# Expert-phase accumulator zeroing: the dedicated semaphore is folded into the chunk counters e_a and e_lo

A Trainium2 kernel in raw Bass, reviewed for correctness before it was run.

## The reference

~~~python
import math
import jax
import jax.numpy as jnp
from jax import lax
import numpy as np
D_MODEL = 1024
BATCH = 1
SEQ = 256
DEPTH = 2
GRID_W = 64
CTX_LEN = 256
N_EVEN = (DEPTH + 1) // 2
N_ODD = DEPTH // 2
EPS = 1e-6
N_MOD = 6
GROUP_DIM = 64
HY_WIDTH = 3 * D_MODEL // 4
FN_WIDTH = D_MODEL - HY_WIDTH
FN_GROUPS = FN_WIDTH // GROUP_DIM
EVEN_IN = 3 * HY_WIDTH + FN_WIDTH
HY_EMB_DIM = 33
HY_FILTER_HIDDEN = 64
HY_DECAY_TARGET = 1e-2
HY_FAST_DECAY_PCT = 0.3
HY_SLOW_DECAY_PCT = 1.5
D_FF = ((8 * D_MODEL // 3 + 255) // 256) * 256
HEAD_DIM = 64
N_Q_HEADS = (D_MODEL // 2) // HEAD_DIM
N_KV_HEADS = 2
Q_PER_KV = N_Q_HEADS // N_KV_HEADS
ATT_WIDTH = N_Q_HEADS * HEAD_DIM
KV_WIDTH = N_KV_HEADS * HEAD_DIM
SC_WIDTH = D_MODEL - ATT_WIDTH
ODD_IN = ATT_WIDTH + 2 * KV_WIDTH + 3 * SC_WIDTH
WINDOW = 128
BLOCK = 128
ROPE_BASE = 10000.0
N_EXPERTS = 8
TOP_K = 2
D_FF_EXPERT = 7 * D_MODEL // 2
NEG_INF = -1e30
kernel_name = "hybrid_hyena_fnet_shortconv_swa_moe_dit"
def rms_norm(x, g):
    xf = x.astype(jnp.float32)
    y = xf * lax.rsqrt(jnp.mean(xf * xf, axis=-1, keepdims=True) + EPS)
    return (y * g.astype(jnp.float32)).astype(x.dtype)
def ada_params(cond, w, b):
    m = jax.nn.silu(cond) @ w + b
    return jnp.split(m[..., None, :], N_MOD, axis=-1)
def modulate(x, g, shift, scale):
    return rms_norm(x, g) * (1 + scale) + shift
def short_conv(u, w):
    L = u.shape[1]
    up = jnp.pad(u, ((0, 0), (1, 1), (0, 0)))
    return up[:, :L] * w[0] + up[:, 1:L + 1] * w[1] + up[:, 2:] * w[2]
def swiglu(h, wg, wu, wd):
    return (jax.nn.silu(h @ wg) * (h @ wu)) @ wd
def hyena_kernel(L, w1, b1, freq, w2, b2, w3):
    f32 = jnp.float32
    t = jnp.linspace(0.0, 1.0, L, dtype=f32)[:, None]
    bands = (HY_EMB_DIM - 1) // 2
    ang = (2.0 * math.pi / L) * jnp.arange(L, dtype=f32)[:, None] * jnp.linspace(1e-4, bands - 1, bands, dtype=f32)[None, :]
    z = jnp.concatenate([t, jnp.cos(ang), -jnp.sin(ang)], axis=-1)
    fr = freq.astype(f32)
    h = jnp.sin(fr * (z @ w1.astype(f32) + b1.astype(f32)))
    h = jnp.sin(fr * (h @ w2.astype(f32) + b2.astype(f32)))
    h = h @ w3.astype(f32)
    max_decay = math.log(HY_DECAY_TARGET) / HY_FAST_DECAY_PCT
    min_decay = math.log(HY_DECAY_TARGET) / HY_SLOW_DECAY_PCT
    deltas = jnp.abs(jnp.linspace(min_decay, max_decay, HY_WIDTH, dtype=f32))
    decay = jnp.exp(-t * deltas[None, :])
    h_fwd = h[:, :HY_WIDTH] * decay
    h_bwd = h[1:, HY_WIDTH:] * decay[1:]
    l1 = jnp.sum(jnp.abs(h_fwd), axis=0) + jnp.sum(jnp.abs(h_bwd), axis=0)
    kern = jnp.concatenate([h_fwd, jnp.zeros((1, HY_WIDTH), f32), h_bwd[::-1]], axis=0)
    return kern / l1
def fft_conv_bidir(u, kern):
    L = u.shape[1]
    n = 2 * L
    u_f = jnp.fft.rfft(u.astype(jnp.float32), n=n, axis=1)
    k_f = jnp.fft.rfft(kern, n=n, axis=0)
    return jnp.fft.irfft(u_f * k_f[None], n=n, axis=1)[:, :L]
def hyena_mix(p, short_w, w1, b1, freq, w2, b2, w3, skip):
    L = p.shape[1]
    p = short_conv(p, short_w)
    x0, x1, v = jnp.split(p, 3, axis=-1)
    u = v * x1
    kern = hyena_kernel(L, w1, b1, freq, w2, b2, w3)
    y = fft_conv_bidir(u, kern).astype(u.dtype) + u * skip
    return x0 * y
def fourier_mix(f):
    B, L, _ = f.shape
    fg = f.astype(jnp.float32).reshape(B, L, FN_GROUPS, GROUP_DIM)
    y = jnp.fft.fft2(fg, axes=(1, 3), norm="ortho").real
    return y.reshape(B, L, FN_WIDTH).astype(f.dtype)
def axial_rope(x, rows, cols):
    half = HEAD_DIM // 2
    quarter = half // 2
    inv_freq = ROPE_BASE ** (-jnp.arange(quarter, dtype=jnp.float32) / quarter)
    xf = x.astype(jnp.float32)
    def rotate(xa, pos):
        ang = pos.astype(jnp.float32)[:, None] * inv_freq[None, :]
        cos = jnp.cos(ang)[None, :, None, :]
        sin = jnp.sin(ang)[None, :, None, :]
        a1, a2 = xa[..., :quarter], xa[..., quarter:]
        return jnp.concatenate([a1 * cos - a2 * sin, a2 * cos + a1 * sin], axis=-1)
    out = jnp.concatenate([rotate(xf[..., :half], rows), rotate(xf[..., half:], cols)], axis=-1)
    return out.astype(x.dtype)
def window_attention(q, k, v, kc, vc, sink):
    B, L = q.shape[0], q.shape[1]
    n_blocks = L // BLOCK
    qg = q.reshape(B, L, N_KV_HEADS, Q_PER_KV, HEAD_DIM)
    kp = jnp.pad(k, ((0, 0), (BLOCK, BLOCK), (0, 0), (0, 0)))
    vp = jnp.pad(v, ((0, 0), (BLOCK, BLOCK), (0, 0), (0, 0)))
    scale = HEAD_DIM ** -0.5
    a_idx = jnp.arange(BLOCK)[:, None]
    b_idx = jnp.arange(3 * BLOCK)[None, :]
    band = jnp.abs(b_idx - BLOCK - a_idx) <= WINDOW
    sink_l = sink.astype(jnp.float32).reshape(1, N_KV_HEADS, Q_PER_KV, 1, 1)
    n_ctx = kc.shape[1]
    def attend_block(i):
        start = i * BLOCK
        qb = lax.dynamic_slice_in_dim(qg, start, BLOCK, axis=1)
        kb = lax.dynamic_slice_in_dim(kp, start, 3 * BLOCK, axis=1)
        vb = lax.dynamic_slice_in_dim(vp, start, 3 * BLOCK, axis=1)
        kpos = start - BLOCK + jnp.arange(3 * BLOCK)
        mask = band & ((kpos >= 0) & (kpos < L))[None, :]
        s_loc = jnp.einsum("bqhgd,bshd->bhgqs", qb, kb).astype(jnp.float32) * scale
        s_loc = jnp.where(mask, s_loc, NEG_INF)
        s_ctx = jnp.einsum("bqhgd,bchd->bhgqc", qb, kc).astype(jnp.float32) * scale
        s_sink = jnp.broadcast_to(sink_l, (B, N_KV_HEADS, Q_PER_KV, BLOCK, 1))
        p = jax.nn.softmax(jnp.concatenate([s_loc, s_ctx, s_sink], axis=-1), axis=-1)
        p_loc = p[..., :3 * BLOCK].astype(v.dtype)
        p_ctx = p[..., 3 * BLOCK:3 * BLOCK + n_ctx].astype(v.dtype)
        return jnp.einsum("bhgqs,bshd->bqhgd", p_loc, vb) + jnp.einsum("bhgqc,bchd->bqhgd", p_ctx, vc)
    out = lax.map(attend_block, jnp.arange(n_blocks))
    return jnp.moveaxis(out, 0, 1).reshape(B, L, ATT_WIDTH)
def context_attention(qc, kc, vc, sink):
    B, C = qc.shape[0], qc.shape[1]
    qg = qc.reshape(B, C, N_KV_HEADS, Q_PER_KV, HEAD_DIM)
    s = jnp.einsum("bqhgd,bshd->bhgqs", qg, kc).astype(jnp.float32) * HEAD_DIM ** -0.5
    s_sink = jnp.broadcast_to(sink.astype(jnp.float32).reshape(1, N_KV_HEADS, Q_PER_KV, 1, 1), (B, N_KV_HEADS, Q_PER_KV, C, 1))
    p = jax.nn.softmax(jnp.concatenate([s, s_sink], axis=-1), axis=-1)[..., :C].astype(vc.dtype)
    return jnp.einsum("bhgqs,bshd->bqhgd", p, vc).reshape(B, C, ATT_WIDTH)
def short_gated_conv_mix(s, conv_w):
    gate_b, gate_c, hx = jnp.split(s, 3, axis=-1)
    return gate_b * short_conv(gate_c * hx, conv_w)
def moe_swiglu(h, router_w, router_b, wg, wu, wd):
    logits = (h @ router_w + router_b).astype(jnp.float32)
    top_val, top_idx = lax.top_k(logits, TOP_K)
    gates = jax.nn.softmax(top_val, axis=-1)
    combine = jnp.einsum("blk,blke->ble", gates, jax.nn.one_hot(top_idx, N_EXPERTS, dtype=jnp.float32)).astype(h.dtype)
    out = jnp.zeros_like(h)
    for e in range(N_EXPERTS):
        out = out + combine[..., e:e + 1] * swiglu(h, wg[e], wu[e], wd[e])
    return out
def even_layer(x, ctx, mod_x, mod_c, norm1, norm2, w_in, hy_short, hy_w1, hy_b1, hy_freq, hy_w2, hy_b2, hy_w3, hy_skip, w_out, ffn_wg, ffn_wu, ffn_wd):
    def run(s, mod):
        sh1, sc1, g1, sh2, sc2, g2 = mod
        p = modulate(s, norm1, sh1, sc1) @ w_in
        y_h = hyena_mix(p[..., :3 * HY_WIDTH], hy_short, hy_w1, hy_b1, hy_freq, hy_w2, hy_b2, hy_w3, hy_skip)
        y_f = fourier_mix(p[..., 3 * HY_WIDTH:])
        s = s + g1 * (jnp.concatenate([y_h, y_f], axis=-1) @ w_out)
        return s + g2 * swiglu(modulate(s, norm2, sh2, sc2), ffn_wg, ffn_wu, ffn_wd)
    x_new = run(x, mod_x)
    ctx_new = run(ctx, mod_c) if mod_c is not None else None
    return x_new, ctx_new
def odd_layer(x, ctx, mod_x, mod_c, rows, cols, need_ctx, norm1, norm2, w_in, q_norm, k_norm, sink, sc_conv, w_out, router_w, router_b, moe_wg, moe_wu, moe_wd):
    B, L, _ = x.shape
    n_ctx = ctx.shape[1]
    csh1, csc1, cg1, csh2, csc2, cg2 = mod_c
    hc = modulate(ctx, norm1, csh1, csc1)
    if need_ctx:
        pc = hc @ w_in
        qc, kc, vc, sc_c = jnp.split(pc, [ATT_WIDTH, ATT_WIDTH + KV_WIDTH, ATT_WIDTH + 2 * KV_WIDTH], axis=-1)
    else:
        kvc = hc @ w_in[:, ATT_WIDTH:ATT_WIDTH + 2 * KV_WIDTH]
        kc, vc = jnp.split(kvc, 2, axis=-1)
    kc = rms_norm(kc.reshape(B, n_ctx, N_KV_HEADS, HEAD_DIM), k_norm)
    vc = vc.reshape(B, n_ctx, N_KV_HEADS, HEAD_DIM)
    sh1, sc1, g1, sh2, sc2, g2 = mod_x
    p = modulate(x, norm1, sh1, sc1) @ w_in
    q, k, v, s = jnp.split(p, [ATT_WIDTH, ATT_WIDTH + KV_WIDTH, ATT_WIDTH + 2 * KV_WIDTH], axis=-1)
    q = axial_rope(rms_norm(q.reshape(B, L, N_Q_HEADS, HEAD_DIM), q_norm), rows, cols)
    k = axial_rope(rms_norm(k.reshape(B, L, N_KV_HEADS, HEAD_DIM), k_norm), rows, cols)
    v = v.reshape(B, L, N_KV_HEADS, HEAD_DIM)
    y_att = window_attention(q, k, v, kc, vc, sink)
    y_sc = short_gated_conv_mix(s, sc_conv)
    x = x + g1 * (jnp.concatenate([y_att, y_sc], axis=-1) @ w_out)
    x = x + g2 * moe_swiglu(modulate(x, norm2, sh2, sc2), router_w, router_b, moe_wg, moe_wu, moe_wd)
    if need_ctx:
        qc = rms_norm(qc.reshape(B, n_ctx, N_Q_HEADS, HEAD_DIM), q_norm)
        yc = jnp.concatenate([context_attention(qc, kc, vc, sink), short_gated_conv_mix(sc_c, sc_conv)], axis=-1) @ w_out
        ctx = ctx + cg1 * yc
        ctx = ctx + cg2 * moe_swiglu(modulate(ctx, norm2, csh2, csc2), router_w, router_b, moe_wg, moe_wu, moe_wd)
    else:
        ctx = None
    return x, ctx
def setup_inputs(seed: int = 0) -> dict:
    key = jax.random.key(seed)
    ks = iter(jax.random.split(key, 48))
    f32 = jnp.float32
    D = D_MODEL
    NE, NO = N_EVEN, N_ODD
    def nrm(shape, scale):
        return jax.random.normal(next(ks), shape, f32) * scale
    def gain(shape):
        return 1.0 + nrm(shape, 0.02)
    return {
        "x": nrm((BATCH, SEQ, D), 1.0),
        "c": nrm((BATCH, D), 1.0),
        "ctx": nrm((BATCH, CTX_LEN, D), 1.0),
        "c_ctx": nrm((D,), 1.0),
        "e_ada_w": nrm((NE, D, N_MOD * D), D ** -0.5),
        "e_ada_b": nrm((NE, N_MOD * D), 0.02),
        "e_norm1": gain((NE, D)),
        "e_norm2": gain((NE, D)),
        "e_w_in": nrm((NE, D, EVEN_IN), D ** -0.5),
        "e_hy_short": nrm((NE, 3, 3 * HY_WIDTH), 3 ** -0.5),
        "e_hy_w1": nrm((NE, HY_EMB_DIM, HY_FILTER_HIDDEN), HY_EMB_DIM ** -0.5),
        "e_hy_b1": nrm((NE, HY_FILTER_HIDDEN), 0.02),
        "e_hy_freq": gain((NE, HY_FILTER_HIDDEN)),
        "e_hy_w2": nrm((NE, HY_FILTER_HIDDEN, HY_FILTER_HIDDEN), HY_FILTER_HIDDEN ** -0.5),
        "e_hy_b2": nrm((NE, HY_FILTER_HIDDEN), 0.02),
        "e_hy_w3": nrm((NE, HY_FILTER_HIDDEN, 2 * HY_WIDTH), HY_FILTER_HIDDEN ** -0.5),
        "e_hy_skip": nrm((NE, HY_WIDTH), 1.0),
        "e_w_out": nrm((NE, D, D), D ** -0.5),
        "e_ffn_wg": nrm((NE, D, D_FF), D ** -0.5),
        "e_ffn_wu": nrm((NE, D, D_FF), D ** -0.5),
        "e_ffn_wd": nrm((NE, D_FF, D), D_FF ** -0.5),
        "o_ada_w": nrm((NO, D, N_MOD * D), D ** -0.5),
        "o_ada_b": nrm((NO, N_MOD * D), 0.02),
        "o_norm1": gain((NO, D)),
        "o_norm2": gain((NO, D)),
        "o_w_in": nrm((NO, D, ODD_IN), D ** -0.5),
        "o_q_norm": gain((NO, HEAD_DIM)),
        "o_k_norm": gain((NO, HEAD_DIM)),
        "o_sink": nrm((NO, N_Q_HEADS), 0.5),
        "o_sc_conv": nrm((NO, 3, SC_WIDTH), 3 ** -0.5),
        "o_w_out": nrm((NO, D, D), D ** -0.5),
        "o_router_w": nrm((NO, D, N_EXPERTS), D ** -0.5),
        "o_router_b": nrm((NO, N_EXPERTS), 0.01),
        "o_moe_wg": nrm((NO, N_EXPERTS, D, D_FF_EXPERT), D ** -0.5),
        "o_moe_wu": nrm((NO, N_EXPERTS, D, D_FF_EXPERT), D ** -0.5),
        "o_moe_wd": nrm((NO, N_EXPERTS, D_FF_EXPERT, D), D_FF_EXPERT ** -0.5),
    }
def reference(x, c, ctx, c_ctx,
              e_ada_w, e_ada_b, e_norm1, e_norm2, e_w_in, e_hy_short, e_hy_w1, e_hy_b1, e_hy_freq,
              e_hy_w2, e_hy_b2, e_hy_w3, e_hy_skip, e_w_out, e_ffn_wg, e_ffn_wu, e_ffn_wd,
              o_ada_w, o_ada_b, o_norm1, o_norm2, o_w_in, o_q_norm, o_k_norm, o_sink, o_sc_conv,
              o_w_out, o_router_w, o_router_b, o_moe_wg, o_moe_wu, o_moe_wd):
    L = x.shape[1]
    n_rows = L // GRID_W
    rows = jnp.repeat(jnp.arange(n_rows, dtype=jnp.int32), GRID_W)
    cols = jnp.tile(jnp.arange(GRID_W, dtype=jnp.int32), n_rows)
    for layer in range(DEPTH):
        j = layer // 2
        need_ctx = layer < DEPTH - 1
        if layer % 2 == 0:
            mod_x = ada_params(c, e_ada_w[j], e_ada_b[j])
            mod_c = ada_params(c_ctx, e_ada_w[j], e_ada_b[j]) if need_ctx else None
            x, ctx = even_layer(x, ctx, mod_x, mod_c, e_norm1[j], e_norm2[j], e_w_in[j], e_hy_short[j],
                                e_hy_w1[j], e_hy_b1[j], e_hy_freq[j], e_hy_w2[j], e_hy_b2[j], e_hy_w3[j],
                                e_hy_skip[j], e_w_out[j], e_ffn_wg[j], e_ffn_wu[j], e_ffn_wd[j])
        else:
            mod_x = ada_params(c, o_ada_w[j], o_ada_b[j])
            mod_c = ada_params(c_ctx, o_ada_w[j], o_ada_b[j])
            x, ctx = odd_layer(x, ctx, mod_x, mod_c, rows, cols, need_ctx, o_norm1[j], o_norm2[j], o_w_in[j],
                               o_q_norm[j], o_k_norm[j], o_sink[j], o_sc_conv[j], o_w_out[j],
                               o_router_w[j], o_router_b[j], o_moe_wg[j], o_moe_wu[j], o_moe_wd[j])
    return x
_drawn_inputs = setup_inputs
def setup_inputs(seed=0):
    import zlib
    import numpy as np
    out = dict(_drawn_inputs(seed))
    spreads = {}
    factors = {'e_hy_b1': 8.0,
     'e_hy_freq': 8.0,
     'e_hy_b2': 5.5,
     'o_q_norm': 8.0,
     'o_k_norm': 8.0,
     'o_sink': 8.0,
     'o_router_b': 11.531,
     'o_norm2': 2.771}
    for name, (base, spread) in spreads.items():
        noise = np.random.default_rng([zlib.crc32(name.encode()), seed]).standard_normal(out[name].shape)
        drawn = base * np.exp(spread * noise) if base else spread * noise
        out[name] = jnp.asarray(drawn.astype(out[name].dtype))
    for name, factor in factors.items():
        out[name] = (out[name] * factor).astype(out[name].dtype)
    return out
~~~

## The kernel before

This version passed the check below.

Parts that the change does not touch are left out, as marked.

~~~python
from contextlib import ExitStack
import numpy as np
import concourse.bass as bass
from concourse import mybir
F32 = mybir.dt.float32
F32R = mybir.dt.float32r
I32 = mybir.dt.int32
ACT = mybir.ActivationFunctionType
ALU = mybir.AluOpType
AX = mybir.AxisListType
P = 128
D = 1024
KT = D // P
L = 256
T = 2 * L
EPS = 1e-6
HY = 768
HT = HY // P
HALF = HY // 2
FF_PAIRS = 2816 // 256
NEXP = 8
CHUNK = 512
NCH = 3584 // CHUNK
ROUND_BLOCKS = 6 * NCH
OVER = 3
NTAB = NEXP + OVER + 1
RAW = 6
SPLIT = 3
BLK = 2048
POOL_SLOT = 5
ADA_BLOCKS = 48
WIN, WOUT, FFN = 10, 4, 6 * FF_PAIRS
OWIN, OWOUT = 9, 4
J_WIN = 0
J_WOUT = J_WIN + WIN
J_FFN = J_WOUT + WOUT
J_OWIN = J_FFN + FFN
J_OWOUT = J_OWIN + OWIN
J_MOE = J_OWOUT + OWOUT
WIN_TILES = [18, 19] + [s + 2 * i + a for i in range(3) for s in (6, 12, 0) for a in range(2)]
OWIN_TILES = [4, 5, 0, 1, 2, 3] + [6 + s + i for i in range(4) for s in (4, 8, 0)]
VEC = {}
# ... lines 43 to 50 left out
NVEC = _columns()
HEADS = [h for i in range(4) for h in (i, i + 4)]
ROUND = 1.5 * 2 ** 23
TURN = (6.28125, float(2 * np.pi - 6.28125))
def gate_block(c):
    return 6 * c - 2 if c else 0
def down_block(c):
    return 6 * c + 8 if c < NCH - 1 else ROUND_BLOCKS - 2
class Steps:
    def __init__(self, engine, sem):
# ... lines 61 to 69 left out
def build(nc, a, out):
    ctx = ExitStack()
    with ctx:
        def sb(name, shape, dt=F32, where=ctx):
            return where.enter_context(nc.sbuf_tensor(name, shape, dt))
        def sem(name):
            return ctx.enter_context(nc.semaphore(name))
# ... lines 77 to 199 left out
        ps = [ctx.enter_context(nc.psum_tensor(f"ps{i}", [P, 512], F32)) for i in range(8)]
# ... lines 201 to 231 left out
        n_h = sem("n_h")
        n_hi = sem("n_hi")
        n_ready = sem("n_ready")
        w_ps = sem("w_ps")
        w_mid = sem("w_mid")
        w_free = sem("w_free")
        u_made = sem("u_made")
        ut_ps = sem("ut_ps")
        ut_copy = sem("ut_copy")
        fn_ab = sem("fn_ab")
        fn_abc = sem("fn_abc")
        m_ps = sem("m_ps")
        m_z = sem("m_z")
        m_hi = sem("m_hi")
        m_ready = sem("m_ready")
        x_ps = sem("x_ps")
        x_prod = sem("x_prod")
        x_spec = sem("x_spec")
        skips = sem("skips")
        o_ps = sem("o_ps")
        res_done = sem("res_done")
        ff_silu = sem("ff_silu")
        ff_a = sem("ff_a")
        ff_hi = sem("ff_hi")
        ff_lo = sem("ff_lo")
        ff_d = sem("ff_d")
        ff_added = sem("ff_added")
        q_ps = sem("q_ps")
        q_sq = sem("q_sq")
        q_raw = sem("q_raw")
        q_ms = sem("q_ms")
        q_root = sem("q_root")
        q_n = sem("q_n")
        q_rot = sem("q_rot")
        q_done = sem("q_done")
        v_copy = sem("v_copy")
        v_ps = sem("v_ps")
        v_done = sem("v_done")
        s_gc = sem("s_gc")
        s_hx = sem("s_hx")
        s_y = sem("s_y")
        a_s = sem("a_s")
        a_ctx = sem("a_ctx")
        a_loc = sem("a_loc")
        a_max = sem("a_max")
        a_sink = sem("a_sink")
        a_exp = sem("a_exp")
        a_p = sem("a_p")
        a_t = sem("a_t")
        a_tc = sem("a_tc")
        a_o = sem("a_o")
        r_lg = sem("r_lg")
        r_sub = sem("r_sub")
        r_exp = sem("r_exp")
        r_sel = sem("r_sel")
        r_pos = sem("r_pos")
        r_tab = sem("r_tab")
        t_ps = sem("t_ps")
        t_hi = sem("t_hi")
        t_lo = sem("t_lo")
        misc = sem("misc")
        misc_free = sem("misc_free")
        hot_made = sem("hot_made")
        down_zero = sem("down_zero")
        g_hi = sem("g_hi")
        e_silu = sem("e_silu")
        e_a = sem("e_a")
        e_t = sem("e_t")
        e_hi = sem("e_hi")
        e_lo = sem("e_lo")
        e_yhi = sem("e_yhi")
        e_y = sem("e_y")
        y_done = sem("y_done")
        stored = sem("stored")
        dve_s = sem("dve_s")
        block = ctx.enter_context(nc.Block())
        def oin_free(n):
            if n < 6:
                return (v_copy, 1) if n == 1 else (q_raw, max(n, 1))
            return (s_gc, s_hx, s_y)[(n - 6) % 3], (n - 6) // 3 + 1
        def col(name, i=0, n=1):
            at = VEC[name].start + i
            return vec[:, at:at + n]
        def half(ap):
            return ap.rearrange("p (s t) -> p s t", s=2)
        def split_block(j):
            return whi[:, j % SPLIT, :], wlo[:, j % SPLIT, :]
        @block.sync
        def _(sp):
            def load(slot, uses, src, n=BLK):
                if not (isinstance(uses, int) and uses == 1):
                    sp.wait_ge(raw_free[slot], uses - 1)
                sp.dma_start(raw[:, slot, 0:n], src).then_inc(raw_loaded[slot], 16)
            def at(src, i):
                return src[bass.ds(i, 1)].rearrange("a p n -> p (a n)")
            for s in range(RAW):
                load(s, 1, a["w_ada"][s])
            with sp.Fori(1, ADA_BLOCKS // RAW) as r:
                for s in range(RAW):
                    load(s, r + 1, at(a["w_ada"], r * RAW + s))
            for j in range(WIN):
                load(*block_at(J_WIN + j), a["w_in"][j])
            for j in range(WOUT):
                load(*block_at(J_WOUT + j), a["w_out"][j])
            with sp.Fori(0, FF_PAIRS) as r:
                for s in range(6):
                    load(*block_at(J_FFN + s, r, 6), at(a["w_ffn"], r * 6 + s), BLK // 2)
            for j in range(OWIN):
                load(*block_at(J_OWIN + j), a["w_oin"][j])
            for j in range(OWOUT):
                load(*block_at(J_OWOUT + j), a["w_oout"][j])
            def round_of(r, expert):
                for i in range(ROUND_BLOCKS):
                    load(*block_at(J_MOE + i, r, ROUND_BLOCKS), at(a["w_moe"], expert * ROUND_BLOCKS + i))
            with sp.Fori(0, NEXP) as r:
                round_of(r, r)
            sp.wait_ge(r_tab, 1)
            crowded = sp.value_load(infoi[0:1, 0:1], min_val=0, max_val=OVER)
            with sp.Fori(NEXP, NEXP + OVER) as r:
                with sp.If(r < crowded + NEXP):
                    round_of(r, sp.value_load(infoi[0:1, bass.ds(r - (NEXP - 1), 1)], min_val=0, max_val=NEXP - 1))
            sp.wait_ge(y_done, KT)
            sp.dma_start(out.rearrange("(k p) t -> p k t", p=P), res[:, :, 0:L]).then_inc(stored, 16)
            sp.wait_ge(stored, 16)
        @block.tensor
        def _(pe):
            mm = nc.tensor.matmul
# ... lines 359 to 621 left out
                        m.then_inc(a_o, 1)
            pe.wait_ge(a_ctx, 16)
            pe.wait_ge(a_loc, 16)
            project_out(J_OWOUT, (4, 5, 6, 7, 0, 1, 2, 3), L, (16, (9, 9, 9, 9, 11, 11, 11, 11)))
            pe.wait_ge(res_done, 16 + KT)
            norm_mean(3, ssum, L)
            pe.wait_ge(n_ready, 32)
            pe.wait_ge(c_moe, 64)
            for t in range(2):
                for k in range(KT):
                    m = mm(ps[6][:, t * NEXP:(t + 1) * NEXP], ht[:, k, t * P:(t + 1) * P], rw[:, k, :],
                           start=(k == 0), stop=(k == KT - 1))
            m.then_inc(r_lg, 1)
            for t in range(2):
                for h in range(2):
                    for i in range(4):
                        m = nc.tensor.transpose(ps[2 * t + h][:, i * P:(i + 1) * P],
                                                ht[:, 4 * h + i, t * P:(t + 1) * P], ident[:])
                    m.then_inc(t_ps, 1)
            pe.wait_ge(r_sel, 1)
            mm(ps[7][:, 0:8], tri[:, 0], sel[:, 0], start=True, stop=True)
            mm(ps[7][:, 8:16], tri[:, 1], sel[:, 0], start=True, stop=False)
            mm(ps[7][:, 8:16], tri[:, 0], sel[:, 1], start=False, stop=True)
            mm(ps[7][:, 16:24], tri[:, 1], sel[:, 0], start=True, stop=False)
            mm(ps[7][:, 16:24], tri[:, 1], sel[:, 1], start=False, stop=True).then_inc(r_pos, 1)
            def gather(h, made):
                pe.wait_ge(hot_made, made)
                for kk in range(4):
                    k = 4 * h + kk
                    for i in range(4):
                        src = hklo if i % 2 else hkhi
                        m = mm(ps[7][:, kk * P:(kk + 1) * P], src[:, i // 2, k * P:(k + 1) * P], hot[:, i // 2],
                               start=(i == 0), stop=(i == 3))
                m.then_inc(misc, 1)
            def scatter(q):
                for kk in range(2):
                    k = 2 * q + kk
                    mm(ps[7][:, kk * L:(kk + 1) * L], yhi[:, k * P:(k + 1) * P], hott[:], start=True, stop=False)
                    m = mm(ps[7][:, kk * L:(kk + 1) * L], ylo[:, k * P:(k + 1) * P], hott[:], start=False, stop=True)
                m.then_inc(misc, 1)
            pe.wait_ge(t_lo, 4)
            gather(0, 1)
            pe.wait_ge(misc_free, 1)
            gather(1, 1)
            def round_of(r):
                def block_wait(i):
                    wait_block(J_MOE + i, r, ROUND_BLOCKS)
                    return J_MOE + i
                def rhs(j, at):
                    return whi[:, j % SPLIT, at:at + CHUNK], wlo[:, j % SPLIT, at:at + CHUNK]
                def chunk_in(c, first, bank):
                    for h in range(2):
                        j = block_wait(first + h)
                        for kk in range(4):
                            k = 4 * h + kk
                            w = rhs(j, kk * CHUNK)
                            mm(ps[bank][:], ghi[:, k], w[0], start=(k == 0), stop=False)
                            mm(ps[bank][:], ghi[:, k], w[1], start=False, stop=False)
                            m = mm(ps[bank][:], glo[:, k], w[0], start=False, stop=(k == KT - 1))
                        m.then_inc(used, 1)
                def gate(c):
                    if c == 0:
                        pe.wait_ge(misc_free, 7 * r + 2)
                    pe.wait_ge(e_a, NCH * r + max(c - 1, 0))
                    chunk_in(c, gate_block(c), c % 2)
                def up(c):
                    chunk_in(c, gate_block(c) + 2, 2 + c % 2)
                def turn(c):
                    pe.wait_ge(e_a, NCH * r + c + 1)
                    pe.wait_ge(e_lo, NCH * r + c)
                    for i in range(4):
                        m = nc.tensor.transpose(ps[6][:, i * P:(i + 1) * P], am[:, i * P:(i + 1) * P], ident[:])
                    m.then_inc(e_t, 1)
                def down(c):
                    pe.wait_ge(e_lo, NCH * r + c + 1)
                    if c == 0:
                        pe.wait_ge(e_y, r + 1)
                    for h in range(2):
                        j = block_wait(down_block(c) + h)
                        for i in range(4):
                            f, n = 2 * h + i // 2, i % 2
                            w = rhs(j, (i // 2) * D + n * CHUNK)
                            mm(ps[4 + n][:], athi[:, f], w[0], start=(c == 0 and f == 0), stop=False)
                            mm(ps[4 + n][:], athi[:, f], w[1], start=False, stop=False)
                            m = mm(ps[4 + n][:], atlo[:, f], w[0], start=False, stop=(c == NCH - 1 and f == 3))
                        m.then_inc(used, 1)
                def spare(i):
                    pe.wait_ge(misc_free, 2 + 7 * r + i)
                for c in range(NCH):
                    gate(c)
                    if c:
                        turn(c - 1)
                    up(c)
                    if c == NCH - 1:
                        spare(5)
                        gather(0, r + 2)
                    if c:
                        down(c - 1)
                    if c == 0:
                        pe.wait_ge(e_y, r + 1)
                    if c < 4:
                        spare(c)
                        scatter(c)
                    if c == 4:
                        spare(4)
                        for t in range(2):
                            nc.tensor.transpose(ps[7][:, t * P:(t + 1) * P], hot[:, t].bitcast(F32), ident[:])
                        for t in range(2):
                            m = mm(ps[7][:, 256:257], hot[:, t].bitcast(F32), cw[:, t:t + 1],
                                   start=(t == 0), stop=(t == 1))
                        m.then_inc(misc, 1)
                turn(NCH - 1)
                spare(6)
                gather(1, r + 2)
                down(NCH - 1)
            with pe.Fori(0, NEXP) as r:
                round_of(r)
            crowded = pe.value_load(infoi[0:1, 0:1], min_val=0, max_val=OVER)
            with pe.Fori(NEXP, NEXP + OVER) as r:
                with pe.If(r < crowded + NEXP):
                    round_of(r)
            pe.wait_ge(e_y, crowded + (NEXP + 1))
            for q in range(4):
                pe.wait_ge(misc_free, crowded * 7 + (2 + 7 * NEXP + q))
                scatter(q)
        @block.scalar
        def _(act):
            def copy(dst, src, scale=1.0):
                return nc.scalar.activation(dst, src, ACT.Copy, scale=scale)
            def split(j, turn=0, per=0, n=BLK):
                slot, uses = block_at(j, turn, per)
                act.wait_ge(raw_loaded[slot], uses * 16)
                if per or j >= SPLIT:
                    act.wait_ge(used, turn * per + (j - SPLIT + 1) if per else j - SPLIT + 1)
                copy(whi[:, j % SPLIT, 0:n], raw[:, slot, 0:n]).then_inc(hi_made, 1)
            done = [0]
            def until(j_end):
                while done[0] < j_end:
# ... lines 760 to 781 left out
            def norm_act(n, src, ready, sqb, rs, width, h_free, full=None):
                for d in range(KT):
                    act.wait_ge(*ready(d))
                    if d >= 2:
                        act.wait_ge(n_sum, 7 * n + max(1, d - 2))
                    nc.scalar.activation(sqb[:, d % 2, 0:width], src[:, d, 0:width], ACT.Square).then_inc(n_sq, 1)
                act.wait_ge(n_mean, n + 1)
# ... lines 789 to 864 left out
                if n < 6 or (n - 6) % 3 == 0:
                    act.wait_ge(*((used, J_OWIN + n // 2 + 1) if n % 2 else (q_ps, n // 2 + 1)))
                src = ps[n % 4]
                if n == 0:
                    nc.scalar.activation(qsq[:, 0], src[:], ACT.Square).then_inc(q_sq, 1)
                    copy(qraw[:, 0], src[:]).then_inc(q_raw, 1)
                elif n == 1:
                    copy(vt[:], src[:]).then_inc(v_copy, 1)
                elif n < 6:
                    y, at = n // 2, (n % 2) * L
                    nc.scalar.activation(qsq[:, y, at:at + L], src[:, 0:L], ACT.Square).then_inc(q_sq, 1)
                    copy(qraw[:, y, at:at + L], src[:, 0:L]).then_inc(q_raw, 1)
                elif (n - 6) % 3 == 0:
                    if n > 6:
                        act.wait_ge(s_hx, (n - 6) // 3)
                    copy(gcs[:], src[:, 0:L]).then_inc(s_gc, 1)
                if n == 4:
                    qk_root(0)
                if n == 7:
                    qk_root(1)
                if n == 9:
                    qk_root(2)
            act.wait_ge(used, J_OWOUT)
            act.wait_ge(s_y, 4)
            copy(hhi[:, 4:8, 0:L], ysc[:]).then_inc(m_hi, 1)
            for b in range(2):
                for x in range(8):
                    g = 8 * b + x
                    act.wait_ge(a_s, g + 1)
                    copy(sc[:, x, L:T], ps[x % 4][:, L:T], 0.125).then_inc(a_ctx, 1)
                act.wait_ge(a_max, b + 1)
                nc.scalar.activation(esink[:], esink[:], ACT.Exp).then_inc(a_sink, 1)
                for x in range(8):
                    nc.scalar.activation(sc[:, x], sc[:, x], ACT.Exp, bias=nmax[:, x:x + 1],
                                         accum_out=ssm[:, x:x + 1]).then_inc(a_exp, 1)
                for x in range(8):
                    g = 8 * b + x
                    act.wait_ge(a_t, g + 1)
                    if g >= 2:
                        act.wait_ge(a_o, g - 1)
                    copy(pt[:, x % 2], ps[4 + x % 2][:].rearrange("p (s c) -> p s c", s=4)).then_inc(a_tc, 1)
                act.wait_ge(a_o, 8 * b + 8)
                copy(hhi[:, 0:4, b * P:(b + 1) * P],
                     ps[6 + b][:].rearrange("p (k c) -> p k c", k=4)).then_inc(m_hi, 1)
            for j in range(OWOUT):
                act.wait_ge(used, J_OWOUT + j + 1)
                until(min(J_OWOUT + j + 4, J_MOE))
            norm_act(3, res, lambda d: (res_done, 16 + d + 1), sq, rstd, L, J_MOE, full=ht)
            act.wait_ge(r_sub, 1)
            nc.scalar.activation(ex[:], ex[:], ACT.Exp).then_inc(r_exp, 1)
            for i in range(4):
                act.wait_ge(t_ps, i + 1)
                copy(hkhi[:, i // 2, (i % 2) * 512:(i % 2) * 512 + 512], ps[i][:]).then_inc(t_hi, 1)
            def split_gathered(h, count, gathered):
                act.wait_ge(misc, count)
                copy(ghi[:, 4 * h:4 * h + 4, :], ps[7][:].rearrange("p (k c) -> p k c", k=4)).then_inc(g_hi, 1)
            split_gathered(0, 1, 0)
            split_gathered(1, 2, 0)
            def result_hi():
                for n in range(2):
                    nc.scalar.activation(yhi[:, n * CHUNK:(n + 1) * CHUNK], ps[4 + n][:], ACT.Identity,
                                         scale=wslot[:]).then_inc(e_yhi, 1)
            act.wait_ge(zeroed, 4)
            act.wait_ge(down_zero, 1)
            def round_of(r):
                def chunk_hi(c):
                    act.wait_ge(e_t, NCH * r + c + 1)
                    copy(athi[:], ps[6][:].rearrange("p (k c) -> p k c", k=4)).then_inc(e_hi, 1)
                for x in range(ROUND_BLOCKS):
                    if x == 3:
                        act.wait_ge(used, r * ROUND_BLOCKS + J_MOE)
                        act.wait_ge(misc_free, 7 * r + 2)
                        result_hi()
                    for c in range(NCH):
                        if x == gate_block(c) + 4:
                            act.wait_ge(used, r * ROUND_BLOCKS + (J_MOE + gate_block(c) + 2))
                            act.wait_ge(e_a, NCH * r + c)
                            nc.scalar.activation(sg[:], ps[c % 2][:], ACT.Silu).then_inc(e_silu, 1)
                        if c < NCH - 1 and x == down_block(c):
                            chunk_hi(c)
                    if x == 30:
                        act.wait_ge(misc, 7 * r + 7)
                        copy(hott[:], ps[7][:, 0:L])
                        copy(wslot[:], ps[7][:, L:L + 1]).then_inc(misc_free, 1)
                    if x == 40:
                        split_gathered(0, 7 * r + 8, r)
                    split(J_MOE + x, r, ROUND_BLOCKS)
                chunk_hi(NCH - 1)
                split_gathered(1, 7 * r + 9, r)
            with act.Fori(0, NEXP) as r:
                round_of(r)
            crowded = act.value_load(infoi[0:1, 0:1], min_val=0, max_val=OVER)
            with act.Fori(NEXP, NEXP + OVER) as r:
                with act.If(r < crowded + NEXP):
                    round_of(r)
            act.wait_ge(used, crowded * ROUND_BLOCKS + (NEXP * ROUND_BLOCKS + J_MOE))
            result_hi()
        @block.vector
        def _(dve):
            vv = nc.vector
            own = Steps(dve, dve_s)
            def split(j, turn=0, per=0, n=BLK):
                slot, uses = block_at(j, turn, per)
                if slot == POOL_SLOT:
                    return
                dve.wait_ge(hi_made, turn * per + (j + 1) if per else j + 1)
                vv.tensor_tensor(wlo[:, j % SPLIT, 0:n], raw[:, slot, 0:n], whi[:, j % SPLIT, 0:n].bitcast(F32),
                                 ALU.subtract).then_inc(raw_free[slot], 1)
            done = [0]
            def until(j_end):
                while done[0] < j_end:
                    j = done[0]
                    split(j, n=BLK // 2 if J_FFN <= j < J_OWIN else BLK)
                    done[0] += 1
            dve.wait_ge(c_even, 48)
            for i in range(2):
                dve.wait_ge(f_ps, i + 1)
                if i:
                    dve.wait_ge(f_sin, 1)
                own.step(vv.tensor_scalar(sarg[:], ps[i][0:64, 0:L], col("b1" if i == 0 else "b2")[0:64],
                                          col("freq")[0:64], ALU.add, ALU.mult))
                own.step(vv.tensor_scalar(rstd0[0:64, 0:L], sarg[:], float(1 / (2 * np.pi)), ROUND, ALU.mult, ALU.add))
                own.step(vv.tensor_scalar(rstd0[0:64, 0:L], rstd0[0:64, 0:L], ROUND, None, ALU.subtract))
                for part in TURN:
                    own.step(vv.scalar_tensor_tensor(out=sarg[:], in0=rstd0[0:64, 0:L], scalar=-part, in1=sarg[:],
                                                     op0=ALU.mult, op1=ALU.add))
                vv.tensor_scalar(sarg[:], sarg[:], 3.1415925, -3.1415925, ALU.min, ALU.max).then_inc(f_arg, 1)
            dve.wait_ge(c_filt, 16 * 6)
            for h in range(2):
                dve.wait_ge(f_ps, 3 + h)
                if h:
                    dve.wait_ge(f_l1, 1)
                for t in range(2):
                    vv.tensor_tensor(hf[:, t], ps[t][:, 0:HALF], decay[:, t, h * HALF:(h + 1) * HALF], ALU.mult)
                    m = vv.tensor_tensor(hb[:, t], ps[2 + t][:, 0:HALF], decay[:, t, h * HALF:(h + 1) * HALF], ALU.mult)
                own.step(m)
                own.step(vv.memset(hb[0:1, 0, :], 0.0))
                vv.tensor_tensor(hs[:], hf[:], hb[:], ALU.add)
                vv.tensor_tensor(hd[:], hf[:], hb[:], ALU.subtract).then_inc(f_taps, 1)
            dve.wait_ge(f_l1, 2)
# ... lines 1005 to 1168 left out
                v = ps[5][:].rearrange("p (s c) -> p s c", s=4)
                vv.tensor_copy(vpad[:, :, 0, 0:64], v[:, :, 0:64])
                vv.tensor_copy(vpad[:, :, 1, 64:128], v[:, :, 64:128]).then_inc(v_done, 1)
            for n in range(2 * OWIN):
                until(min(J_OWIN + n // 2 + 3, J_MOE))
                i, kind = (n - 6) // 3, (n - 6) % 3
                if n >= 6 and kind:
                    dve.wait_ge(*((used, J_OWIN + n // 2 + 1) if n % 2 else (q_ps, n // 2 + 1)))
                if n >= 6 and kind == 1:
                    dve.wait_ge(s_gc, i + 1)
                    vv.tensor_tensor(gm[:], gcs[:], ps[n % 4][:, 0:L], ALU.mult).then_inc(s_hx, 1)
                    dve.wait_ge(s_hx, i + 1)
                    own.step(vv.tensor_scalar(gcv[:], gm[:], col("sc", 4 + i), None, ALU.mult))
                    own.step(vv.scalar_tensor_tensor(out=gcv[:, 1:L], in0=gm[:, 0:L - 1], scalar=col("sc", i),
                                                     in1=gcv[:, 1:L], op0=ALU.mult, op1=ALU.add))
                    own.step(vv.scalar_tensor_tensor(out=gcv[:, 0:L - 1], in0=gm[:, 1:L], scalar=col("sc", 8 + i),
                                                     in1=gcv[:, 0:L - 1], op0=ALU.mult, op1=ALU.add))
                if n >= 6 and kind == 2:
                    vv.tensor_tensor(ysc[:, i], ps[n % 4][:, 0:L], gcv[:], ALU.mult).then_inc(s_y, 1)
                    dve.wait_ge(s_y, i + 1)
                if n == 4:
                    pad_v()
                    qk_norm(0)
                if n == 7:
                    qk_turn(0)
                    qk_norm(1)
                if n == 9:
                    qk_norm(2)
                if n == 10:
                    qk_turn(1)
                if n == 12:
                    qk_turn(2)
            dve.wait_ge(m_hi, 9)
            vv.tensor_tensor(hlo[:, 4:8, 0:L], ysc[:], hhi[:, 4:8, 0:L].bitcast(F32), ALU.subtract).then_inc(m_ready, 1)
            dve.wait_ge(c_mask, 16)
            for b in range(2):
                for x in range(8):
                    g = 8 * b + x
                    dve.wait_ge(a_ctx, g + 1)
                    vv.scalar_tensor_tensor(out=sc[:, x, 0:L], in0=ps[x % 4][:, 0:L], scalar=0.125, in1=mask[:, b],
                                            op0=ALU.mult, op1=ALU.add).then_inc(a_loc, 1)
                dve.wait_ge(a_ctx, 8 * b + 8)
                dve.wait_ge(a_loc, 8 * b + 8)
                own.step(vv.tensor_reduce(smax[:], sc[:], AX.X, ALU.max))
                own.step(vv.tensor_tensor(smax[:], smax[:], col("sink", 0, 8), ALU.max))
                vv.tensor_tensor(esink[:], col("sink", 0, 8), smax[:], ALU.subtract)
                vv.tensor_scalar(nmax[:], smax[:], -1.0, None, ALU.mult).then_inc(a_max, 1)
                dve.wait_ge(a_exp, 8 * b + 8)
                own.step(vv.tensor_tensor(sden[:], ssm[:], esink[:], ALU.add))
                own.step(vv.reciprocal(sden[:], sden[:]))
                for x in range(8):
                    vv.tensor_scalar(sc[:, x], sc[:, x], sden[:, x:x + 1], None, ALU.mult).then_inc(a_p, 1)
                dve.wait_ge(m_hi, 10 + b)
                vv.tensor_tensor(hlo[:, 0:4, b * P:(b + 1) * P], ps[6 + b][:].rearrange("p (k c) -> p k c", k=4),
                                 hhi[:, 0:4, b * P:(b + 1) * P].bitcast(F32), ALU.subtract).then_inc(m_ready, 1)
            for n in range(KT):
                residual(n, J_OWOUT + n // 2, 8, omod, L, min(J_OWOUT + n // 2 + 3, J_MOE))
            norm_dve(3, res, sq, rstd, L, omod, 24, full=ht)
            def by_expert(x):
                return x.unsqueeze(2).to_broadcast([P, 2, NEXP, NEXP])
            def by_token(x):
                return x.unsqueeze(2).to_broadcast([P, 2, NEXP])
            dve.wait_ge(c_moe, 64)
            for n in range(2):
                m = vv.memset(ps[4 + n][:], 0.0)
            m.then_inc(down_zero, 1)
            dve.wait_ge(r_lg, 1)
            own.step(vv.tensor_tensor(lg[:], ps[6][:, 0:16].rearrange("p (t e) -> p t e", t=2),
                                      col("router_b", 0, 8).unsqueeze(1).to_broadcast([P, 2, NEXP]), ALU.add))
            own.step(vv.tensor_reduce(top[:], lg[:], AX.X, ALU.max))
            vv.tensor_tensor(ex[:], lg[:], by_token(top[:]), ALU.subtract).then_inc(r_sub, 1)
            mine = lg[:].unsqueeze(3).to_broadcast([P, 2, NEXP, NEXP])
            vv.tensor_tensor(gt[:], by_expert(lg[:]), mine, ALU.is_gt)
            own.step(vv.tensor_tensor(eq[:], by_expert(lg[:]), mine, ALU.is_equal))
            own.step(vv.tensor_tensor(eq[:], eq[:], low[:].unsqueeze(1).to_broadcast([P, 2, NEXP, NEXP]), ALU.mult))
            own.step(vv.tensor_tensor(gt[:], gt[:], eq[:], ALU.add))
            own.step(vv.tensor_reduce(rank[:], gt[:], AX.X, ALU.add))
            vv.tensor_scalar(sel[:], rank[:], 2.0, None, ALU.is_lt).then_inc(r_sel, 1)
            dve.wait_ge(r_sel, 1)
            dve.wait_ge(r_exp, 1)
            own.step(vv.tensor_tensor(ex[:], ex[:], sel[:], ALU.mult))
            own.step(vv.tensor_reduce(den[:], ex[:], AX.X, ALU.add))
            own.step(vv.reciprocal(den[:], den[:]))
            own.step(vv.tensor_tensor(ctab[:, :, 0:NEXP], ex[:], by_token(den[:]), ALU.mult))
            dve.wait_ge(r_pos, 1)
            slot = ptab[:, :, 0:NEXP]
            own.step(vv.scalar_tensor_tensor(out=slot, in0=ps[7][:, 0:16].rearrange("p (t e) -> p t e", t=2),
                                             scalar=1.0, in1=sel[:], op0=ALU.add, op1=ALU.mult))
            own.step(vv.tensor_scalar(slot, slot, 1.0, None, ALU.subtract))
            own.step(vv.tensor_scalar(ov[:], ps[7][:, 16:24], float(P), None, ALU.is_gt))
            ovb = ov[:].unsqueeze(1).to_broadcast([P, NEXP, NEXP])
            own.step(vv.tensor_tensor(gt[:, 0], low[:], ovb, ALU.mult))
            own.step(vv.tensor_reduce(ovr[:], gt[:, 0], AX.X, ALU.add))
            for i in range(OVER):
                own.step(vv.scalar_tensor_tensor(out=osel[:], in0=ovr[:], scalar=float(i), in1=ov[:],
                                                 op0=ALU.is_equal, op1=ALU.mult))
                both = osel[:].unsqueeze(1).to_broadcast([P, 2, NEXP])
                own.step(vv.scalar_tensor_tensor(out=obc[:], in0=slot, scalar=float(1 - P), in1=both,
                                                 op0=ALU.add, op1=ALU.mult))
                own.step(vv.tensor_reduce(ptab[:, :, NEXP + i], obc[:], AX.X, ALU.add))
                own.step(vv.tensor_scalar(ptab[:, :, NEXP + i:NEXP + i + 1], ptab[:, :, NEXP + i:NEXP + i + 1],
                                          1.0, None, ALU.subtract))
                own.step(vv.tensor_tensor(obc[:], ctab[:, :, 0:NEXP], both, ALU.mult))
                own.step(vv.tensor_reduce(ctab[:, :, NEXP + i], obc[:], AX.X, ALU.add))
                own.step(vv.tensor_tensor(obc[:, 0], osel[:], enum[:], ALU.mult))
                own.step(vv.tensor_reduce(info[:, 1 + i:2 + i], obc[:, 0], AX.X, ALU.add))
            own.step(vv.memset(ptab[:, :, NTAB - 1:NTAB], -1.0))
            own.step(vv.memset(ctab[:, :, NTAB - 1:NTAB], 0.0))
            own.step(vv.tensor_reduce(info[:, 0:1], ov[:], AX.X, ALU.add))
            vv.tensor_copy(infoi[:], info[:]).then_inc(r_tab, 1)
            def one_hot(turn):
                vv.tensor_copy(cw[:].unsqueeze(2), ctab[:, :, bass.ds(turn, 1)])
                for t in range(2):
                    m = vv.tensor_scalar(hot[:, t], iota[:], ptab[:, t, bass.ds(turn, 1)], None, ALU.is_equal)
                m.then_inc(hot_made, 1)
            dve.wait_ge(c_iota, 16)
            one_hot(0)
            for i in range(4):
                at = slice((i % 2) * 512, (i % 2) * 512 + 512)
                dve.wait_ge(t_hi, i + 1)
                vv.tensor_tensor(hklo[:, i // 2, at], ps[i][:], hkhi[:, i // 2, at].bitcast(F32),
                                 ALU.subtract).then_inc(t_lo, 1)
            def gathered_lo(h, count):
                dve.wait_ge(g_hi, count)
                k = slice(4 * h, 4 * h + 4)
                vv.tensor_tensor(glo[:, k, :], ps[7][:].rearrange("p (k c) -> p k c", k=4), ghi[:, k, :].bitcast(F32),
                                 ALU.subtract).then_inc(misc_free, 1)
            gathered_lo(0, 1)
            gathered_lo(1, 2)
# ... lines 1298 to 1309 left out
            def round_of(r):
                def chunk_lo(c):
                    dve.wait_ge(e_hi, NCH * r + c + 1)
                    vv.tensor_tensor(atlo[:], ps[6][:].rearrange("p (k c) -> p k c", k=4), athi[:].bitcast(F32),
                                     ALU.subtract).then_inc(e_lo, 1)
                for x in range(ROUND_BLOCKS):
                    if x == 3:
                        result_lo_part(2 * r + 2)
                    for c in range(NCH):
                        if x == gate_block(c) + 6:
                            dve.wait_ge(used, r * ROUND_BLOCKS + (J_MOE + gate_block(c) + 4))
                            dve.wait_ge(e_silu, NCH * r + c + 1)
                            vv.tensor_tensor(am[:], sg[:], ps[2 + c % 2][:], ALU.mult).then_inc(e_a, 1)
                        if c < NCH - 1 and x == down_block(c):
                            chunk_lo(c)
                    if x in (6, 12, 18, 24):
# ... lines 1326 to 1332 left out
                    split(J_MOE + x, r, ROUND_BLOCKS)
                chunk_lo(NCH - 1)
                gathered_lo(1, 2 * r + 4)
            with dve.Fori(0, NEXP) as r:
# ... lines 1337 to 1507 left out
def layout(x):
# ... lines 1509 to 1531 left out
    a["w_oout"] = column_tiles(np.concatenate([heads[h] for h in HEADS] + [w[512:]], 0))
    gate, up = (x[n][0].reshape(NEXP, 2, 4, P, NCH, CHUNK).transpose(4, 0, 1, 3, 2, 5)
                for n in ("o_moe_wg", "o_moe_wu"))
    down = x["o_moe_wd"][0].reshape(NEXP, NCH, 2, 2, P, D).transpose(1, 0, 2, 4, 3, 5)
    moe = np.empty((NEXP, ROUND_BLOCKS, P, BLK), np.float32)
    for c in range(NCH):
        g = gate_block(c)
        moe[:, g:g + 2] = gate[c].reshape(NEXP, 2, P, BLK)
# ... lines 1540 to 1545 left out
def kernel(**inputs):
# ... lines 1547 to 1550 left out
    a = {n: nc.dram_tensor(n, v.shape, F32, kind="ExternalInput").ap() for n, v in arrays.items()}
    out = nc.dram_tensor("out", (D, L), F32, kind="ExternalOutput").ap()
# ... lines 1553 to 1556 left out
~~~

## The change

The change frees one semaphore. The two memsets that clear the down-projection banks `ps[4]` and `ps[5]` before the expert rounds now announce themselves on `e_a` and `e_lo`, which otherwise count finished activation chunks and finished low halves. Each counter therefore starts the rounds at one, and every wait on either counter is raised by one. The scalar engine waits for one on both counters where it used to wait on `down_zero`.

~~~diff
--- before.py
+++ after.py
@@ -291,9 +291,8 @@
         t_lo = sem("t_lo")
         misc = sem("misc")
         misc_free = sem("misc_free")
         hot_made = sem("hot_made")
-        down_zero = sem("down_zero")
         g_hi = sem("g_hi")
         e_silu = sem("e_silu")
         e_a = sem("e_a")
         e_t = sem("e_t")
@@ -681,20 +680,20 @@
                         m.then_inc(used, 1)
                 def gate(c):
                     if c == 0:
                         pe.wait_ge(misc_free, 7 * r + 2)
-                    pe.wait_ge(e_a, NCH * r + max(c - 1, 0))
+                    pe.wait_ge(e_a, NCH * r + (max(c - 1, 0) + 1))
                     chunk_in(c, gate_block(c), c % 2)
                 def up(c):
                     chunk_in(c, gate_block(c) + 2, 2 + c % 2)
                 def turn(c):
-                    pe.wait_ge(e_a, NCH * r + c + 1)
-                    pe.wait_ge(e_lo, NCH * r + c)
+                    pe.wait_ge(e_a, NCH * r + (c + 2))
+                    pe.wait_ge(e_lo, NCH * r + (c + 1))
                     for i in range(4):
                         m = nc.tensor.transpose(ps[6][:, i * P:(i + 1) * P], am[:, i * P:(i + 1) * P], ident[:])
                     m.then_inc(e_t, 1)
                 def down(c):
-                    pe.wait_ge(e_lo, NCH * r + c + 1)
+                    pe.wait_ge(e_lo, NCH * r + (c + 2))
                     if c == 0:
                         pe.wait_ge(e_y, r + 1)
                     for h in range(2):
                         j = block_wait(down_block(c) + h)
@@ -924,9 +923,10 @@
                 for n in range(2):
                     nc.scalar.activation(yhi[:, n * CHUNK:(n + 1) * CHUNK], ps[4 + n][:], ACT.Identity,
                                          scale=wslot[:]).then_inc(e_yhi, 1)
             act.wait_ge(zeroed, 4)
-            act.wait_ge(down_zero, 1)
+            act.wait_ge(e_a, 1)
+            act.wait_ge(e_lo, 1)
             def round_of(r):
                 def chunk_hi(c):
                     act.wait_ge(e_t, NCH * r + c + 1)
                     copy(athi[:], ps[6][:].rearrange("p (k c) -> p k c", k=4)).then_inc(e_hi, 1)
@@ -937,9 +937,9 @@
                         result_hi()
                     for c in range(NCH):
                         if x == gate_block(c) + 4:
                             act.wait_ge(used, r * ROUND_BLOCKS + (J_MOE + gate_block(c) + 2))
-                            act.wait_ge(e_a, NCH * r + c)
+                            act.wait_ge(e_a, NCH * r + (c + 1))
                             nc.scalar.activation(sg[:], ps[c % 2][:], ACT.Silu).then_inc(e_silu, 1)
                         if c < NCH - 1 and x == down_block(c):
                             chunk_hi(c)
                     if x == 30:
@@ -1228,11 +1228,10 @@
                 return x.unsqueeze(2).to_broadcast([P, 2, NEXP, NEXP])
             def by_token(x):
                 return x.unsqueeze(2).to_broadcast([P, 2, NEXP])
             dve.wait_ge(c_moe, 64)
-            for n in range(2):
-                m = vv.memset(ps[4 + n][:], 0.0)
-            m.then_inc(down_zero, 1)
+            vv.memset(ps[4][:], 0.0).then_inc(e_a, 1)
+            vv.memset(ps[5][:], 0.0).then_inc(e_lo, 1)
             dve.wait_ge(r_lg, 1)
             own.step(vv.tensor_tensor(lg[:], ps[6][:, 0:16].rearrange("p (t e) -> p t e", t=2),
                                       col("router_b", 0, 8).unsqueeze(1).to_broadcast([P, 2, NEXP]), ALU.add))
             own.step(vv.tensor_reduce(top[:], lg[:], AX.X, ALU.max))
~~~

## The check

The check is the build for the chip, then a run in the instruction-level simulator with its race detector on. The run must end, and the outputs must be finite and agree with the reference within bounds. The ways it can end:

A. it passes
B. a data race: two accesses to the same memory (SBUF, PSUM or DRAM) that nothing orders, a PSUM bank conflict among them
C. a semaphore race: a wait that different increments can meet, or an increment or clear that is not ordered with a wait and can change what the wait sees
D. deadlock or hang: instructions wait on each other for ever, whether the build finds the cycle, the simulator stops, or the run times out
E. NaN or inf turns up in an output or on the way
F. wrong values: finite, but they differ from the reference by more than the check allows
G. a read of memory that was never written or still holds another tile's data, or an access out of bounds
H. the build refuses the kernel: no space, an operand or instruction that the hardware rules do not allow, or a check of the builder such as low-precision accumulation
I. the chip stops the program with an error

## The review, before the run

**Zeroed banks.** DVE writes `ps[4]` and `ps[5]` with `vv.memset(ps[4][:], 0.0).then_inc(e_a, 1)` and `vv.memset(ps[5][:], 0.0).then_inc(e_lo, 1)`. The first reader is ACT's `result_hi()` at `x == 3` of round 0. Before the rounds ACT runs `act.wait_ge(e_a, 1)` and `act.wait_ge(e_lo, 1)`, one wait per bank. Both must be present, since `e_a` alone would cover only `ps[4]`, and both are. PE next writes these banks in `down(0)`, behind `pe.wait_ge(e_y, r + 1)` as before. The memsets keep their place in DVE's stream, so their order against earlier users of the banks is unchanged.

**e_a counts.** The only increments shown are the memset and the `am` product, both on DVE. After `am(c)` of round r the value is 1 + 7r + c + 1.
- `turn(c)` waits 7r + c + 2, which is exactly `am(c)` finished.
- `gate(c)` waits 7r + max(c-1, 0) + 1. For c = 2 in round 0 that is 2, so `am(0)` has finished and bank `c % 2` is free. For c = 0 it is 7r + 1, the whole previous round.
- ACT's Silu waits 7r + c + 1, so the previous `am` has read `sg` before it is overwritten.
- In round 10, the last possible, the counter ends at 78. `turn(6)` asks for 70 + 8 = 78, `gate(6)` for 76 and Silu(6) for 77.

**e_lo counts.** The increments are the memset and `chunk_lo`, both on DVE. After `chunk_lo(c)` the value is 7r + c + 2.
- `down(c)` waits 7r + c + 2, so `atlo` of that chunk is ready.
- `turn(c)` waits 7r + c + 1, so `chunk_lo(c-1)` has finished reading `ps[6]` before the new transposes. At c = 0 it covers all earlier rounds.
- The last `down(6)` asks for 78 and the counter reaches 78.

**A missed wait.** A wait left at its old value would be one too weak and would release an engine early. Every visible use of the two counters is shifted: three in `gate` and `turn`, one in `down`, one in ACT's round. `chunk_hi` waits on `e_t` and `chunk_lo` on `e_hi`, neither of which moved. `am` and `atlo` are protected against overwriting by `used` and by PE order through `e_t` and `e_hi`, so they need no shift.

**Semaphore order.** Each counter is raised by one engine in program order, and the first `am` comes long after the memset. No wait can be met by a different engine's increment. Skipped crowded rounds are skipped alike on PE and ACT by `r < crowded + NEXP`, and the new offset is constant, so it survives the skip.

**Hang.** The new nonzero waits in round 0 are `gate(0)`, `gate(1)`, `turn(0)` on `e_lo` and Silu(0), all at 1. The memsets come before DVE's `dve.wait_ge(r_lg, 1)` and depend on nothing in the rounds. PE's `gate(0)` already needs `misc_free` at 2, which DVE raises after the memsets. No cycle appears.

**Shapes, build and numerics.** The tiles, matmul flags and arithmetic are untouched. The memsets are still fp32 over a full bank. The loop expression `NCH * r + (c + 2)` has the form already used for `used`. One semaphore fewer cannot exceed a limit. The removed name `down_zero` has no remaining use in the shown text.

**Least trusted place.** The omitted end of the vector block, with the omitted `result_lo_part` and the omitted Pool code, could hold an unshifted wait on `e_a` or `e_lo`. The visible roles argue against it. DVE produces both counters, `result_lo_part` sits in the result hand-over through `e_yhi` and `e_y`, and Pool owns the split of `POOL_SLOT` blocks and cannot read PSUM, as the Trainium skill page "PSUM — Partial Sum Buffer" states.

Chances: A 92%, B 3%, C 1.5%, D 1%, E 0.3%, F 1%, G 0.5%, H 0.5%, I 0.2%.

Forecast: A

## The result

The version passed the check.

## Which parts matter

Each of these was run through the same check:

- the change without its part at lines 690 to 691 (from `pe.wait_ge(e_a, NCH * r + c + 1)`) of the kernel before: failed with a data race ("RaceCondition: Single-core race (core 0) / READ(am) without proper synchronization with prior op WRITE(am) which is DVE instruction #645, but this READ is only synchronized with DVE instructions through #644. / Prior Instruction I-7732 : DVE TensorTensor wait:S[e_silu]>=R[DVE_tmp_7729] out=[dt.float32@am_set:[[512, 128], [1, 512]]] in=[dt.float32@sg_set:[[512, 128], [1, 512]], dt.float32@ps2_set:[[512, 128], [1, 512]]] op=AluOpType.mult  update:S[e_a]++1")

## Why

The change holds because both counters gain exactly one count before the rounds, on the engine that already raised them, and every visible wait on them moves by one. The check passed, so no wait in the lines left out above upset that run.

**The wait that carries the most weight.** The product `vv.tensor_tensor(am[:], sg[:], ps[2 + c % 2][:], ALU.mult).then_inc(e_a, 1)` brings `e_a` to 7r + c + 2, because the memset of `ps[4]` gave the first count. `turn(c)` waits `pe.wait_ge(e_a, NCH * r + (c + 2))`, which is that value. With the old `+ c + 1`, the first `turn(0)` would ask for 1, and the memset alone meets that. PE could then transpose `am` before the product is written.

One run decides this. With the two waits of `turn` left at their old values, the check reported "READ(am) without proper synchronization with prior op WRITE(am)". The write is DVE #645 and the read was ordered only through #644. The printed write takes `ps2_set`, so its chunk is an even one. The round is not counted out here.

That run also shows that no other wait covers the read. For c below 6, `gate(c + 1)` precedes `turn(c)` and asks for 7r + c + 1, one short of the product.

**The other line of the same part.** `pe.wait_ge(e_lo, NCH * r + (c + 1))` keeps the transposes off `ps[6]` until `chunk_lo(c - 1)` has read it. By PE's order, `down(c - 1)` comes before `turn(c)` and asks `e_lo` for the same 7r + c + 1. Across rounds, the earlier `down(NCH - 1)` asks for 7r + 1, which is what `turn(0)` asks. An old value there would probably be harmless alone (not run). The failed run reverted both lines and its message names only `am`.

**Gate banks.** For c of 2 or more, `gate(c)` asks for 7r + c. `turn(c - 2)`, earlier on PE, already asked for that value. `gate(0)` is covered the same way by the last `turn` of the round before. An unshifted `gate` would lean on `turn` (not run).

**sg.** Silu(c) waits 7r + c + 1, so the previous product has read `sg`. For c from 1 to 6, `chunk_hi(c - 1)` runs just before it at the same x: `down_block(c - 1)` and `gate_block(c) + 4` are both 6c + 2. Its wait on `e_t` follows the transpose of the previous `am`, so there is a second order through PE (not run without the shift).

**atlo.** `down(c)` waits `e_lo` at 7r + c + 2, the value after `chunk_lo(c)`. The old value would be met by `chunk_lo(c - 1)`, or by the memset in the first round, and `down` could read `atlo` too early. For c below 6, whether the block waits would hide that depends on `block_at` and `wait_block`, which are left out above. At c = 6 DVE's splits cannot hide it, since `chunk_lo(NCH - 1)` follows every split of its round (not run).

**Zeroed banks.** `act.wait_ge(e_a, 1)` and `act.wait_ge(e_lo, 1)` order both memsets before `result_hi`. ACT also passes `act.wait_ge(r_sub, 1)`, which DVE raises after both memsets, so there is a second order through DVE's program order (not run without the two waits).

**Ends.** Eleven rounds of seven give 77, plus one is 78. The last `turn` and the last `down` of round 10 both ask for 78, so no wait outruns its counter.

The evidence does not settle which of the other shifts are needed singly. Only one part was run without.

## On a chip

A simulator pass leaves open a run on the chip, and none is shown here. The order relies on an increment attached to an engine instruction firing when that instruction completes, which the Trainium skill page "PSUM — Partial Sum Buffer" states. The memsets, products and subtractions that raise these counters all carry their increments that way in the code.

## The review in hindsight

The forecast was right. The deciding step was counting both counters with their new start: "After `am(c)` of round r the value is 1 + 7r + c + 1", set against the value in `turn(c)`. The run with `turn` left unshifted agrees with the figure, since the read of `am` was then not ordered after its write.

There is one real flaw. The review treats every shift as equally necessary: "A wait left at its old value would be one too weak and would release an engine early." By PE's program order, `turn(c - 2)` already asks `e_a` for the value that `gate(c)` asks. `down(c - 1)` asks `e_lo` for the value that `turn(c)` asks. Those two waits would probably be weak alone without releasing anything early (not run).

In the same way, "Both must be present, since `e_a` alone would cover only `ps[4]`" passes over `act.wait_ge(r_sub, 1)`, which stands earlier in ACT's stream and is raised by DVE after both memsets. Neither point changes the forecast. Looking for such earlier waits would also have shown that `turn` on `e_a` has no earlier wait on that counter that asks for as much.

## What to carry to other kernels

When a one-time event is folded into a running counter ahead of its other increments, every wait written for those increments should move by the same amount; a wait left behind can be met one increment too early. In the run above, two such waits left at their old values were enough for a data race on `am`. Check each wait against the value its own producer leaves, and then look for an earlier wait on the same engine that asks for as much, to see which waits may have nothing behind them.
